# Layer 0 pre-mixer normalisation: the scalar engine makes two of the eight high-half chunks of `hh` from the moved activations

A Trainium2 kernel in raw Bass, reviewed for correctness before it was run.

## The reference

~~~python
import jax, jax.numpy as jnp
from jax import lax
import numpy as np
D_MODEL = 1024
BATCH = 1
SEQ = 128
DEPTH = 2
DEC_BATCH = 1
DEC_SEQ = 256
PAST_LEN = 128
GRID_W = 64
N_HEADS = 8
QK_NOPE = 64
QK_ROPE = 32
QK_DIM = QK_NOPE + QK_ROPE
V_DIM = 64
Q_LORA = 384
KV_LORA = 256
ROPE_THETA = 10000.0
Q_BLOCK = 128
LRU_WIDTH = 1024
LRU_BLOCKS = 8
LRU_BW = LRU_WIDTH // LRU_BLOCKS
CONV_W = 4
LRU_C = 8.0
FF_HIDDEN = -(-8 * D_MODEL // (3 * 256)) * 256
N_MOD = 6
EPS = 1e-6
OFF_KV = Q_LORA
OFF_KR = OFF_KV + KV_LORA
OFF_LX = OFF_KR + QK_ROPE
OFF_LG = OFF_LX + LRU_WIDTH
OFF_MG = OFF_LG + LRU_WIDTH
IN_COLS = OFF_MG + 2 * D_MODEL
kernel_name = "hybrid_mla_rglru_diffusion_step"
def rms_norm(x, g):
    xf = x.astype(jnp.float32)
    y = xf * lax.rsqrt(jnp.mean(xf * xf, axis=-1, keepdims=True) + EPS)
    return (y * g.astype(jnp.float32)).astype(x.dtype)
def axial_rope_tables(n_tokens):
    rows = n_tokens // GRID_W
    row = jnp.repeat(jnp.arange(rows, dtype=jnp.float32), GRID_W)
    col = jnp.tile(jnp.arange(GRID_W, dtype=jnp.float32), rows)
    n_freq = QK_ROPE // 4
    inv = ROPE_THETA ** (-jnp.arange(n_freq, dtype=jnp.float32) / n_freq)
    ang = jnp.concatenate([row[:, None] * inv, col[:, None] * inv], axis=-1)
    return jnp.cos(ang), jnp.sin(ang)
def apply_rope(x, cos, sin):
    half = QK_ROPE // 2
    x1 = x[..., :half].astype(jnp.float32)
    x2 = x[..., half:].astype(jnp.float32)
    return jnp.concatenate([x1 * cos - x2 * sin, x1 * sin + x2 * cos], axis=-1).astype(x.dtype)
def attend(q, k, v):
    b, lq, h, dk = q.shape
    nb = lq // Q_BLOCK
    qb = jnp.swapaxes(q.reshape(b, nb, Q_BLOCK, h, dk), 0, 1)
    scale = dk ** -0.5
    def block(qi):
        s = jnp.einsum("bqhd,bkhd->bhqk", qi, k, preferred_element_type=jnp.float32) * scale
        p = jax.nn.softmax(s, axis=-1).astype(v.dtype)
        return jnp.einsum("bhqk,bkhd->bqhd", p, v)
    o = lax.map(block, qb)
    return jnp.swapaxes(o, 0, 1).reshape(b, lq, h * v.shape[-1])
def centred_conv(x, w, b):
    L = x.shape[1]
    xp = jnp.pad(x, ((0, 0), (CONV_W // 2, CONV_W - 1 - CONV_W // 2), (0, 0)))
    out = b
    for t in range(CONV_W):
        out = out + xp[:, t:t + L] * w[t]
    return out
def block_diag(x, w, b):
    bsz, L, _ = x.shape
    y = jnp.einsum("blnd,nde->blne", x.reshape(bsz, L, LRU_BLOCKS, LRU_BW), w)
    return y.reshape(bsz, L, LRU_WIDTH) + b
def rg_lru_direction(x, w_rg, b_rg, w_ig, b_ig, lam, h0, reverse):
    r = jax.nn.sigmoid(block_diag(x, w_rg, b_rg).astype(jnp.float32))
    i = jax.nn.sigmoid(block_diag(x, w_ig, b_ig).astype(jnp.float32))
    log_a = -LRU_C * jax.nn.softplus(-lam.astype(jnp.float32)) * r
    a = jnp.exp(log_a)
    u = jnp.sqrt(-jnp.expm1(2.0 * log_a)) * i * x.astype(jnp.float32)
    def step(h, au):
        a_t, u_t = au
        h = a_t * h + u_t
        return h, h
    h_last, hs = lax.scan(step, h0.astype(jnp.float32),
                          (jnp.swapaxes(a, 0, 1), jnp.swapaxes(u, 0, 1)), reverse=reverse)
    return jnp.swapaxes(hs, 0, 1), h_last
def mixer(h, p, latent, ckv_ctx, krope_ctx, hf0, hb0):
    b, L, _ = h.shape
    proj = h @ p["w_in"]
    q_lat = proj[..., :OFF_KV]
    kv_lat = proj[..., OFF_KV:OFF_KR]
    k_rope = proj[..., OFF_KR:OFF_LX]
    lru_x = proj[..., OFF_LX:OFF_LG]
    lru_gate = proj[..., OFF_LG:OFF_MG]
    merge = proj[..., OFF_MG:]
    q = (rms_norm(q_lat, p["g_q"]) @ p["w_q_up"]).reshape(b, L, N_HEADS, QK_DIM)
    q_nope, q_rope = q[..., :QK_NOPE], q[..., QK_NOPE:]
    ckv = rms_norm(kv_lat, p["g_kv"])
    if latent:
        cos, sin = axial_rope_tables(L)
        q_rope = apply_rope(q_rope, cos[:, None, :], sin[:, None, :])
        k_rope = apply_rope(k_rope, cos, sin)
        ckv_keys = jnp.concatenate([ckv, ckv_ctx.astype(ckv.dtype)], axis=1)
        krope_keys = jnp.concatenate([k_rope, krope_ctx.astype(k_rope.dtype)], axis=1)
    else:
        ckv_keys, krope_keys = ckv, k_rope
    lk = ckv_keys.shape[1]
    kv = (ckv_keys @ p["w_kv_up"]).reshape(b, lk, N_HEADS, QK_NOPE + V_DIM)
    k = jnp.concatenate([kv[..., :QK_NOPE],
                         jnp.broadcast_to(krope_keys[:, :, None, :], (b, lk, N_HEADS, QK_ROPE))], axis=-1)
    v = kv[..., QK_NOPE:]
    q = jnp.concatenate([q_nope, q_rope], axis=-1)
    y_mla = attend(q, k, v) @ p["w_o_mla"]
    xc = centred_conv(lru_x, p["conv_w"], p["conv_b"])
    hf_seq, hf = rg_lru_direction(xc, p["w_rg"][0], p["b_rg"][0], p["w_ig"][0], p["b_ig"][0],
                                  p["lru_lambda"][0], hf0, False)
    hb_seq, hb = rg_lru_direction(xc, p["w_rg"][1], p["b_rg"][1], p["w_ig"][1], p["b_ig"][1],
                                  p["lru_lambda"][1], hb0, True)
    y_lru = ((hf_seq + hb_seq).astype(h.dtype) * jax.nn.gelu(lru_gate)) @ p["w_o_lru"]
    gates = jax.nn.sigmoid(merge.astype(jnp.float32)).astype(h.dtype)
    y = (gates[..., :D_MODEL] * y_mla + gates[..., D_MODEL:] * y_lru) @ p["w_out"]
    return y, ckv, k_rope, hf, hb
def swiglu(h, p):
    gu = h @ p["w_ffn_in"]
    return (jax.nn.silu(gu[..., :FF_HIDDEN]) * gu[..., FF_HIDDEN:]) @ p["w_ffn_out"]
def layer(x, mod, p, latent, ckv_ctx, krope_ctx, hf0, hb0):
    sh1, sc1, g1, sh2, sc2, g2 = jnp.split(mod, N_MOD, axis=-1)
    h = rms_norm(x, p["g_pre_mix"]) * (1.0 + sc1) + sh1
    y, ckv, krope, hf, hb = mixer(h, p, latent, ckv_ctx, krope_ctx, hf0, hb0)
    x = x + g1 * rms_norm(y, p["g_post_mix"])
    h = rms_norm(x, p["g_pre_ffn"]) * (1.0 + sc2) + sh2
    x = x + g2 * rms_norm(swiglu(h, p), p["g_post_ffn"])
    return x, ckv, krope, hf, hb
def setup_inputs(seed: int = 0) -> dict:
    key = jax.random.key(seed)
    ks = jax.random.split(key, 40)
    def nrm(k, shape, scale):
        return jax.random.normal(k, shape, jnp.float32) * scale
    a0 = jax.random.uniform(ks[30], (DEPTH, 2, LRU_WIDTH), jnp.float32, 0.9, 0.999)
    s0 = a0 ** (1.0 / LRU_C)
    lam = jnp.log(s0) - jnp.log1p(-s0)
    return {
        "x_prompt": nrm(ks[0], (BATCH, SEQ, D_MODEL), 1.0),
        "x_sample": nrm(ks[1], (DEC_BATCH, DEC_SEQ, D_MODEL), 1.0),
        "cache_ckv": nrm(ks[2], (DEC_BATCH, DEPTH, PAST_LEN, KV_LORA), 1.0),
        "cache_krope": nrm(ks[3], (DEC_BATCH, DEPTH, PAST_LEN, QK_ROPE), 1.0),
        "state_lru_fwd": nrm(ks[4], (DEC_BATCH, DEPTH, LRU_WIDTH), 0.5),
        "state_lru_bwd": nrm(ks[5], (DEC_BATCH, DEPTH, LRU_WIDTH), 0.5),
        "c": nrm(ks[6], (DEC_BATCH, D_MODEL), 1.0),
        "c_ctx": nrm(ks[7], (D_MODEL,), 1.0),
        "w_mod": nrm(ks[8], (DEPTH, D_MODEL, N_MOD * D_MODEL), 0.5 * D_MODEL ** -0.5),
        "b_mod": nrm(ks[9], (DEPTH, N_MOD * D_MODEL), 0.1),
        "g_pre_mix": 1.0 + nrm(ks[10], (DEPTH, D_MODEL), 0.05),
        "g_post_mix": 1.0 + nrm(ks[11], (DEPTH, D_MODEL), 0.05),
        "g_pre_ffn": 1.0 + nrm(ks[12], (DEPTH, D_MODEL), 0.05),
        "g_post_ffn": 1.0 + nrm(ks[13], (DEPTH, D_MODEL), 0.05),
        "w_in": nrm(ks[14], (DEPTH, D_MODEL, IN_COLS), D_MODEL ** -0.5),
        "g_q": 1.0 + nrm(ks[15], (DEPTH, Q_LORA), 0.05),
        "w_q_up": nrm(ks[16], (DEPTH, Q_LORA, N_HEADS * QK_DIM), Q_LORA ** -0.5),
        "g_kv": 1.0 + nrm(ks[17], (DEPTH, KV_LORA), 0.05),
        "w_kv_up": nrm(ks[18], (DEPTH, KV_LORA, N_HEADS * (QK_NOPE + V_DIM)), KV_LORA ** -0.5),
        "w_o_mla": nrm(ks[19], (DEPTH, N_HEADS * V_DIM, D_MODEL), (N_HEADS * V_DIM) ** -0.5),
        "conv_w": nrm(ks[20], (DEPTH, CONV_W, LRU_WIDTH), CONV_W ** -0.5),
        "conv_b": nrm(ks[21], (DEPTH, LRU_WIDTH), 0.02),
        "w_rg": nrm(ks[22], (DEPTH, 2, LRU_BLOCKS, LRU_BW, LRU_BW), LRU_BW ** -0.5),
        "b_rg": nrm(ks[23], (DEPTH, 2, LRU_WIDTH), 0.1),
        "w_ig": nrm(ks[24], (DEPTH, 2, LRU_BLOCKS, LRU_BW, LRU_BW), LRU_BW ** -0.5),
        "b_ig": nrm(ks[25], (DEPTH, 2, LRU_WIDTH), 0.1),
        "lru_lambda": lam,
        "w_o_lru": nrm(ks[26], (DEPTH, LRU_WIDTH, D_MODEL), LRU_WIDTH ** -0.5),
        "w_out": nrm(ks[27], (DEPTH, D_MODEL, D_MODEL), D_MODEL ** -0.5),
        "w_ffn_in": nrm(ks[28], (DEPTH, D_MODEL, 2 * FF_HIDDEN), D_MODEL ** -0.5),
        "w_ffn_out": nrm(ks[29], (DEPTH, FF_HIDDEN, D_MODEL), FF_HIDDEN ** -0.5),
    }
def reference(x_prompt, x_sample, cache_ckv, cache_krope, state_lru_fwd, state_lru_bwd, c, c_ctx,
              w_mod, b_mod, g_pre_mix, g_post_mix, g_pre_ffn, g_post_ffn, w_in, g_q, w_q_up, g_kv,
              w_kv_up, w_o_mla, conv_w, conv_b, w_rg, b_rg, w_ig, b_ig, lru_lambda, w_o_lru, w_out,
              w_ffn_in, w_ffn_out):
    def params(l):
        return {"g_pre_mix": g_pre_mix[l], "g_post_mix": g_post_mix[l], "g_pre_ffn": g_pre_ffn[l],
                "g_post_ffn": g_post_ffn[l], "w_in": w_in[l], "g_q": g_q[l], "w_q_up": w_q_up[l],
                "g_kv": g_kv[l], "w_kv_up": w_kv_up[l], "w_o_mla": w_o_mla[l], "conv_w": conv_w[l],
                "conv_b": conv_b[l], "w_rg": w_rg[l], "b_rg": b_rg[l], "w_ig": w_ig[l], "b_ig": b_ig[l],
                "lru_lambda": lru_lambda[l], "w_o_lru": w_o_lru[l], "w_out": w_out[l],
                "w_ffn_in": w_ffn_in[l], "w_ffn_out": w_ffn_out[l]}
    x = x_prompt
    bp = x_prompt.shape[0]
    zeros_state = jnp.zeros((bp, LRU_WIDTH), jnp.float32)
    ckvs, kropes, hfs, hbs = [], [], [], []
    for l in range(DEPTH):
        mod_ctx = jax.nn.silu(c_ctx) @ w_mod[l] + b_mod[l]
        x, ckv, krope, hf, hb = layer(x, mod_ctx, params(l), False, None, None, zeros_state, zeros_state)
        ckvs.append(ckv)
        kropes.append(krope)
        hfs.append(hf)
        hbs.append(hb)
    y_prompt = x
    new_ckv = jnp.stack(ckvs, axis=1).astype(x_prompt.dtype)
    new_krope = jnp.stack(kropes, axis=1).astype(x_prompt.dtype)
    new_lru_fwd = jnp.stack(hfs, axis=1).astype(x_prompt.dtype)
    new_lru_bwd = jnp.stack(hbs, axis=1).astype(x_prompt.dtype)
    x = x_sample
    for l in range(DEPTH):
        mod_lat = (jax.nn.silu(c) @ w_mod[l] + b_mod[l])[:, None, :]
        x, _, _, _, _ = layer(x, mod_lat, params(l), True, cache_ckv[:, l], cache_krope[:, l],
                              state_lru_fwd[:, l], state_lru_bwd[:, l])
    y_sample = x
    return (y_prompt, y_sample, new_ckv, new_krope, new_lru_fwd, new_lru_bwd)
_drawn_inputs = setup_inputs
def setup_inputs(seed=0):
    import zlib
    import numpy as np
    out = dict(_drawn_inputs(seed))
    spreads = {}
    factors = {'cache_ckv': 4.0, 'cache_krope': 7.963, 'g_post_ffn': 2.8, 'g_q': 8.0, 'b_rg': 3.504}
    for name, (base, spread) in spreads.items():
        noise = np.random.default_rng([zlib.crc32(name.encode()), seed]).standard_normal(out[name].shape)
        drawn = base * np.exp(spread * noise) if base else spread * noise
        out[name] = __import__('jax').numpy.asarray(drawn.astype(out[name].dtype))
    for name, factor in factors.items():
        out[name] = (out[name] * factor).astype(out[name].dtype)
    return out
~~~

## The kernel before

This version passed the check below.

Parts that the change does not touch are left out, as marked.

~~~python
from contextlib import ExitStack
import numpy as np
import concourse.bass as bass
from concourse import mybir
P = 128
D = 1024
DEPTH = 2
PAST = 128
HEADS = 8
NOPE, ROPE, VD = 64, 32, 64
QK = NOPE + ROPE
QL, KVL = 384, 256
LRU = 1024
FF = 2816
NMOD = 6
GRID_W = 64
EPS = 1e-6
TP, TS = 128, 256
T = TP + TS
TK = T + PAST
C = D // P
FC = FF // P
QC, KC = QL // P, KVL // P
OFF_KV = QL
OFF_KR = OFF_KV + KVL
OFF_LX = OFF_KR + ROPE
OFF_LG = OFF_LX + LRU
OFF_MG = OFF_LG + LRU
SCALE = float(QK) ** -0.5
TINY = 1e-30
F = mybir.dt.float32
FR = mybir.dt.float32r
ALU = mybir.AluOpType
ACT = mybir.ActivationFunctionType
AX = mybir.AxisListType
EXP_LN = "natural_log_exp_and_others"
GROUPS = ((0, slice(0, TP)), (1, slice(TP, T)))
ROWS_A = {}
ROWS_B = {}
# ... lines 40 to 47 left out
NA = sum(k for _, k in ROWS_A.values())
NB = sum(k for _, k in ROWS_B.values())
MODS = ((6, "qk", "st_qkv"), (7, "gg1", "small"), (8, "m2a", "outs"), (9, "m1a", "outs"), (4, "m1b", None), (5, "ol1", None))
SUMMED = (10, 0, 2)
LATE = (6, 8)
EARLY = 4
SUM_AT = {(f"fi{1 + q * 5 // 4 // 4}", q * 5 // 4 % 4): ((EARLY, *SUMMED)[q // C], q % C) for q in range(4 * C)}
SUM_AT.update({("fo", 4 + q): (LATE[q // C], q % C) for q in range(2 * C)})
HOSTED = {host: r for r, host, _ in MODS}
PARTIAL = {r: i % 2 for i, (r, _, _) in enumerate(MODS)}
GAINS = {"mix": (4, 5), "ffn": (10, 11)}
TILES = (1, 2, 0)
NEXT = range(4)
FIRST = ((0, 2), (1, 3))
# ... lines 62 to 64 left out
def plan_loads():
    loads = []
    def mod(r, quarters):
        for i in quarters:
            loads.append(Load(("mod", r), 2, 512, False, [("rows", "w_mod", 2 * i, 2, r * 512, 512, 0)]))
# ... lines 70 to 118 left out
LOADS = plan_loads()
RAW = 3
SPL = 5
MODR = 2
SPLIT = [n for n, x in enumerate(LOADS) if x.split]
MODL = [n for n, x in enumerate(LOADS) if not x.split]
SIDX = {n: i for i, n in enumerate(SPLIT)}
MIDX = {n: i for i, n in enumerate(MODL)}
assert len(SPLIT) % RAW == 0 and len(SPLIT) % SPL == 0 and len(MODL) % MODR == 0, (len(LOADS), len(SPLIT))
def of_job(job):
    return [n for n, x in enumerate(LOADS) if x.job == job]
def pieces(load, dst, src):
    size = load.kc * load.cols
    if load.job[:2] not in ("qn", "kv"):
# ... lines 133 to 156 left out
def program(nc, A, plan):
    new_plan = {}
    with ExitStack() as ctx:
        def sb(name, shape, dt=F):
            return ctx.enter_context(nc.sbuf_tensor(name, shape, dt))
        def sem(name):
            return ctx.enter_context(nc.semaphore(name))
# ... lines 164 to 176 left out
        REGION = 2 * FC * T * 4
# ... lines 178 to 228 left out
        TB = T * 4
# ... lines 230 to 259 left out
        TURNED = slice(NOPE, QK)
# ... lines 261 to 263 left out
        ROWS = {which: [nc.alloc_sbuf_tensor_at(f"{name}_{which}", [P, 2, P], F, offset=at + 1024 * i)
                        for i, name in enumerate(("gain_bias", "gain_post", "gain_row"))]
                for which, at in (("mix", arena_at + keys_at), ("ffn", act_at))}
        GAIN = {"mix": gain_mix, "ffn": gain_ffn}
# ... lines 268 to 270 left out
        EARLY_ROWS = [region(f"early_{name}", 36 * TB + 8 * D + 1024 * i, [P, 2, P])
                      for i, name in enumerate(("gain_bias", "gain_post", "gain_row"))]
        late_sums = nc.alloc_sbuf_tensor_at("late_mod_sums", [P, 2, D], F, offset=act_at + 4096)
        gain_rows_out = nc.dram_tensor("gain_rows_out", [2 * DEPTH, 2, D], F, kind="Internal").ap()
# ... lines 275 to 280 left out
        ps = [ctx.enter_context(nc.psum_tensor(f"bank{i}", [P, 512], F)) for i in range(8)]
# ... lines 282 to 291 left out
        PE, AC, VE, GP = tensor_done, scalar_done, vector_done, gpsimd_done
# ... lines 293 to 367 left out
        def _(sp):
# ... lines 369 to 381 left out
            for l in range(DEPTH):
# ... lines 383 to 385 left out
                def vector_rows(l):
# ... lines 387 to 389 left out
                    for dst, rows in ((rows_a, ROWS_A), (rows_b, ROWS_B)):
                        for name, (r0, k) in rows.items():
# ... lines 392 to 396 left out
                            else:
                                src = src[l:l + 1, :].rearrange("a (n p) -> (a n) p", p=P)
                            sp.dma_start(dst[r0:r0 + k, :], src).then_inc(*rows_full.step(by=16))
                    rows_full.also("all", layer=l)
                def gain_inputs(which):
# ... lines 402 to 476 left out
                for n, load in enumerate(LOADS):
# ... lines 478 to 516 left out
                    for part in load.parts:
# ... lines 518 to 523 left out
                        else:
                            _, name, d, n0, o = part
                            dst = slot[:, o:o + 256].rearrange("p (n e) -> p n e", e=P)
                            src = A[name][l:l + 1, d, n0:n0 + 2, :, :]
                            sp.dma_start(dst, src.rearrange("a n k e -> k (a n) e")).then_inc(*full.step(by=16))
                    full.also("load", n)
            for a in TILES:
# ... lines 531 to 573 left out
        def _(pe):
# ... lines 575 to 591 left out
            for l in range(DEPTH):
# ... lines 593 to 595 left out
                def banks_free(job):
                    for (s, *label), prev in reads_before(job):
                        pe.wait_ge(*at(s, *label, prev=prev))
                def split_job(job, high, low, ready=None, ready_high=None, groups=None, after=None, between=None, bank_free=None):
                    if bank_free is None:
                        banks_free(job)
# ... lines 602 to 692 left out
                def gain_sums(which, job):
# ... lines 694 to 710 left out
                    ins.then_inc(*PE.step("gain_sums", which))
                def token_job(job, high, low, ready, after, begin_b, behind_first=None):
                    loads = of_job(job)
                    pairs = len(loads) // 2
# ... lines 715 to 758 left out
                def turn_first(lp, pre, job):
# ... lines 760 to 771 left out
                    for c in range(4):
                        if c < 2:
                            pe.wait_ge(*atp(VE, "sample", pre, c))
                        turned(atp, pre, job, c, (0,), "turned", layer=lp)
                    turn_next(lp, pre, job, 4)
                def turn_next(lp, pre, job, c):
                    atp = in_layer(lp)
                    pe.wait_ge(*atp(VE, "hfull", pre, c - (4 if c < 6 else 2)))
                    turned(atp, pre, job, c, TILES, "turned", layer=lp)
                def turn_between(lp, pre, job, places):
# ... lines 782 to 785 left out
                def first_product(half, i):
                    r = FIRST[half][i]
                    pe.wait_ge(start_mod[r], 16)
                    if half == 1:
                        pe.wait_ge(*at(AC, "moved", 2 + i))
                    o = ps[(2, 4)[half] + i]
                    for k in range(C):
# ... lines 793 to 814 left out
                if l == 0:
# ... lines 816 to 825 left out
                    def late_turned(c):
                        pe.wait_ge(*at(AC, "moved", (c - 4, c - 2)[c > 5]))
                        first_turned(at, c, range(3), "turned")
                    late_turned(4)
# ... lines 830 to 833 left out
                    late_turned(7)
                    split_job("lx0", hh, hl, ready=(VE, "h", "mix"), ready_high=(AC, "hh", "mix"), between=opening_between)
                else:
                    split_job("lx0", hh, hl, ready=(VE, "h", "mix"), ready_high=(AC, "hh", "mix"), between=turn_between(l, "mix", "fo", {3: (5,), 11: (6,), 15: (7,)}))
                split_job("lx1", hh, hl)
                def gate_block(c):
                    n = of_job(f"gates{c // 4}")[c % 4 // 2]
# ... lines 841 to 872 left out
                def keys():
# ... lines 874 to 881 left out
                    tail = slice(P - ROPE, P)
                    nc.tensor.matmul(bank("small", 2)[:, 0:T], rep[tail, :], qkv[tail, 5, :], start=True, stop=True)
                    nc.tensor.matmul(bank("small", 3)[:, 0:TS], reprot[tail, :], qkv[tail, 5, TP:T], start=True, stop=True
                                     ).then_inc(*PE.step("krot"))
                def rows_out():
# ... lines 887 to 891 left out
                    for k in range(KC):
                        nc.tensor.transpose(bank("outs", 0)[:, k * P:k * P + P], qkv[:, QC + k, 0:TP], ident[:, :])
                    nc.tensor.transpose(bank("outs", 1)[:, 0:P], qkv[:, QC + KC, 0:TP], ident[:, :])
                    nc.tensor.transpose(bank("outs", 2)[0:2 * C, 0:P], hst[:, :, :].rearrange("p d c -> p (d c)"), ident[:, :]
                                        ).then_inc(*PE.step("outs"))
                    if l + 1 < DEPTH:
                        pe.wait_ge(*in_layer(l + 1)(rows_full, "all"))
                        nc.tensor.transpose(bank("outs", 3)[:, 0:NA], rows_a[0:NA, :], ident[0:NA, 0:NA])
                        nc.tensor.transpose(bank("outs", 3)[:, NA:NA + NB], rows_b[0:NB, :], ident[0:NB, 0:NB]
                                            ).then_inc(*PE.step("par_next"))
                split_job("qk", hh, hl, between=gates_between(0, (5, 11, 17, 23)))
                split_job("kr", hh, hl, groups=[slice(0, P), slice(160 - P, 160)])
                split_job("gg0", hh, hl)
                split_job("gg1", hh, hl, between=gates_between(1, (5, 11, 17, 23)))
                split_job("m2a", hh, hl, between=once(15, latent_norms))
                split_job("m2b", hh, hl)
                split_job("m1a", hh, hl, between=once(20, keys))
                split_job("m1b", hh, hl, between=once(20, rows_out))
                for j in range(2):
                    job = f"qn{j}"
# ... lines 912 to 1047 left out
                def attention_steps(first):
# ... lines 1049 to 1057 left out
                    return between
                split_job("ol0", hh, hl, ready=(VE, "lru_low"), ready_high=(AC, "lru_high"), between=attention_steps(0))
                attention_step(12)
                split_job("ol1", hh, hl, between=attention_steps(13), bank_free=(VE, "mix_lru"))
                merged_first()
                split_job("om1", oh, ol)
                token_job("wo", hh, hl, "mix_low", {0: lambda: gain_sums("mix", "wo")} if l == 0 else {}, lambda: pe.wait_ge(*at(VE, "mix", 5)))
                turn_first(l, "ffn", "wo")
                for j in range(FC // 2):
                    split_job(f"fi{j}", hh, hl, ready=(VE, "h", "ffn") if j == 0 else None, ready_high=(AC, "hh", "ffn"),
                              between=turn_between(l, "ffn", "wo", {3: (5,), 11: (6,), 15: (7,)}) if j == 0 else None,
                              after={1: early_sums_out} if j == 5 and l + 1 < DEPTH else None)
                def output_sums():
                    gain_sums("ffn", "fo")
# ... lines 1072 to 1078 left out
        def _(ac):
# ... lines 1080 to 1086 left out
            for l in range(DEPTH):
# ... lines 1088 to 1090 left out
                def highs(job, i, ahead=0, layer=l):
                    upto = layer * len(SPLIT) + SIDX[of_job(job)[i]] + ahead
                    while made[0] <= upto:
# ... lines 1094 to 1098 left out
                        for high, w in pieces(LOADS[n], wh[m % SPL], raw[m % RAW]):
                            nc.scalar.activation(high, w, ACT.Copy).then_inc(*AC.step())
                        AC.also("high", n, layer=lm)
                        made[0] += 1
                def square(src, col, *label, layer=l):
                    if used[0] >= 3:
                        ac.wait_ge(AC.sem, used[1][-3])
                    nc.scalar.activation(squares_out[used[0] % 3], src, ACT.Square, accum_out=ss[:, col:col + 1]
                                         ).then_inc(*AC.step(*label, layer=layer))
                    used[0] += 1
                    used[1].append(AC.count)
                def sum_bias(col, bias):
                    ac.wait_ge(*last(l, AC))
                    nc.scalar.activation(ss[:, bias:bias + 1], ss[:, col:col + 1], ACT.Identity, scale=1.0 / D, bias=epsc[:, 0:1]
                                         ).then_inc(*AC.step())
                def root(col, bias, out, *label, layer=l):
                    ac.wait_ge(*last(l, AC))
                    nc.scalar.activation(ss[:, out:out + 1], ss[:, col:col + 1], ACT.Ln, scale=1.0 / D, bias=ss[:, bias:bias + 1]
                                         ).then_inc(*AC.step())
                    ac.wait_ge(*last(l, AC))
                    nc.scalar.activation(ss[:, out:out + 1], ss[:, out:out + 1], ACT.Exp, scale=-0.5).then_inc(*AC.step(*label, layer=layer))
                def y_square(job, post, a, h):
                    ac.wait_ge(*at(PE, job, a, h))
                    square(token_bank(job, a, h)[:, :], 2 * a + h, "ysq", post, a, h)
                    if h == 0:
                        sum_bias(2 * a, 12 + a)
                    else:
                        root(2 * a + 1, 12 + a, 18 + a, "y_root", post, a)
                def x_square(ready, pre, lp, a, h):
                    if ready is not None:
                        ac.wait_ge(*ready)
                    by_vector = a == 0 and ready is not None
                    square(x[:, a, 512 * h:512 * h + 512], 6 + 2 * a + h, *(("first_half", pre) if by_vector and h == 0 else ()), layer=lp)
                    if h == 0:
                        if not by_vector:
                            sum_bias(6 + 2 * a, 15 + a)
                    else:
                        if by_vector:
                            ac.wait_ge(*in_layer(lp)(VE, "first_half", pre))
                        root(7 + 2 * a, 15 + a, 21 + a, "x_root", pre, a, layer=lp)
                        if ready is None:
                            ac.wait_ge(*last(l, AC))
                            nc.scalar.activation(rstd[:, P * a:P * a + P], ident[:, :], ACT.Copy, scale=ss[:, 21 + a:22 + a]
                                                 ).then_inc(*AC.step("diag", a))
                def seam(job, post, pre, lp, next_job):
                    def y(a, h):
                        y_square(job, post, a, h)
                    def xs(a, h):
                        if pre is not None:
                            x_square(at(VE, "x", post, a, h), pre, lp, a, h)
                    for a, h in ((1, 0), (1, 1)):
                        y(a, h)
                    xs(1, 0)
                    xs(1, 1)
                    y(2, 0)
                    y(2, 1)
                    xs(2, 0)
                    y(0, 0)
                    xs(2, 1)
                    y(0, 1)
                    xs(0, 0)
                    xs(0, 1)
                    if pre is not None:
                        highs(next_job, 1, layer=lp)
                        act_highs(pre, lp, next_job, {1: 2, 4: 3})
                def act_highs(pre, lp, next_job, after):
                    atp = in_layer(lp)
                    for c in range(C):
                        ac.wait_ge(*atp(VE, "hfull", pre, c))
                        nc.scalar.activation(hh[:, c, :], t[c % 2][:, :], ACT.Copy).then_inc(*AC.step("hh", pre, c, layer=lp))
                        if c in after:
                            highs(next_job, after[c], layer=lp)
                def inverse_root(which, src, n, dst=rstd):
                    nc.scalar.activation(dst[:, :], src[:, 0:T], ACT.Ln, scale=1.0 / n, bias=epsc[:, 0:1]
                                         ).then_inc(*AC.step("rs", which))
                    ac.wait_ge(*last(l, AC))
                    nc.scalar.activation(dst[:, :], dst[:, :], ACT.Exp, scale=-0.5).then_inc(*AC.step("rstd", which))
                def make_high(dst, src, label, *out):
                    ac.wait_ge(*label)
                    nc.scalar.activation(dst, src, ACT.Copy).then_inc(*AC.step(*out))
                if l == 0:
                    nc.scalar.preload_act_table_set(EXP_LN)
                    ac.wait_ge(start_load, 16 * 3)
                    for a in range(3):
                        ac.wait_ge(start_x[min(a, 1)], 16)
                        for h in range(2):
                            x_square(None, "mix", 0, a, h)
                    for c in range(6):
                        if c == 5:
                            highs("lx0", 0)
                        ac.wait_ge(*at(PE, "turned", "mix", c))
                        nc.scalar.activation(qkv[:, c, :], turn_bank("fo", c)[:, 0:T], ACT.Copy).then_inc(*AC.step("moved", c))
                    act_highs("mix", 0, "lx0", {1: 1, 3: 2, 5: 3})
                ac.wait_ge(*at(VE, "abslam"))
                nc.scalar.activation(lam[0][:, :], lam[1][:, :], ACT.Exp, scale=-1.0).then_inc(*AC.step("explam"))
                highs("lx1", 0)
                ac.wait_ge(*at(VE, "onelam"))
                nc.scalar.activation(lam[1][:, :], lam[2][:, :], ACT.Ln).then_inc(*AC.step("lnlam"))
                highs("lx1", 3)
                def conv_centre(b):
                    for c in range(4 * b, 4 * b + 4):
                        ac.wait_ge(*at(PE, f"lx{b}", c % 4))
                        nc.scalar.activation(xc[:, c, :], bank(f"lx{b}", c % 4)[:, 0:T], ACT.Identity,
                                             scale=par_col("conv_w", 2 * C + c), bias=par_col("conv_b", c)
                                             ).then_inc(*AC.step("conv", c))
                conv_centre(0)
                highs("qk", 0)
                make_high(xch[:, 0, :], xc[:, 0, :], at(VE, "conv", 0), "xc_high", 0)
                highs("gates0", 0)
                make_high(xch[:, 1, :], xc[:, 1, :], at(VE, "conv", 1), "xc_high", 1)
                highs("qk", 1)
                conv_centre(1)
                highs("qk", 2)
                def gate_input_high(c):
                    ac.wait_ge(*at(PE, "gate", c - 2, 3))
                    make_high(xch[:, c % 2, :], xc[:, c, :], at(VE, "conv", c), "xc_high", c)
                def lru_gates(b, after):
                    for j in range(4):
                        c = 4 * b + j
                        if b == 1:
                            ac.wait_ge(*at(VE, "scan", c - 4))
                        for q in range(4):
                            ac.wait_ge(*at(PE, "gate", c, q))
                            dst = (r_ if q < 2 else i_)[:, q % 2, j, :]
                            nc.scalar.activation(dst, bank(f"gate{c}", q)[:, 0:T], ACT.Sigmoid,
                                                 bias=par_col("b_rg" if q < 2 else "b_ig", C * (q % 2) + c)
                                                 ).then_inc(*AC.step())
                        AC.also("gate", c)
                        ac.wait_ge(*last(l, AC))
                        for d in range(2):
                            nc.scalar.activation(tau[:, d, j, :], r_[:, d, j, :], ACT.Tanh,
                                                 scale=decay[:, C * d + c:C * d + c + 1]).then_inc(*AC.step())
                        AC.also("tau", c)
                        if c + 2 < (6, 8)[b]:
                            gate_input_high(c + 2)
                        highs(*after[j])
                def lru_coefficients(b, after):
                    nc.scalar.preload_act_table_set(EXP_LN)
                    ac.wait_ge(*last(l, AC))
                    order = [(j, d) for j in range(4) for d in range(2)]
                    for e in range(len(order) + 2):
                        if e < len(order):
# ... lines 1241 to 1243 left out
                            if e >= 2:
                                ac.wait_ge(*at(VE, "squared_root", c - 1, d))
                            nc.scalar.activation(t[e % 2][:, :], r_[:, d, j, :], ACT.Exp, scale=ndecay2[:, k:k + 1]).then_inc(*AC.step())
                            nc.scalar.activation(r_[:, d, j, :], r_[:, d, j, :], ACT.Exp, scale=ndecay[:, k:k + 1]
                                                 ).then_inc(*AC.step("a", c, d))
                        if e >= 2 and e % 2 == 0:
                            j = e // 2 - 1
                            c = 4 * b + j
                            ac.wait_ge(*at(VE, "squared_root", c, 1))
                            nc.scalar.activation(tau[:, :, j, :], tau[:, :, j, :], ACT.Ln, bias=epsc[:, 1:2]).then_inc(*AC.step())
                            ac.wait_ge(*last(l, AC))
                            nc.scalar.activation(tau[:, :, j, :], tau[:, :, j, :], ACT.Exp, scale=0.5).then_inc(*AC.step("root", c))
                        if e in after:
                            highs(*after[e])
                        if b == 0 and e in (2, 3):
                            latents(e + 2)
# ... lines 1260 to 1263 left out
                def latents(c):
                    job, b = ("qk", c) if c < 4 else ("kr", c - 4)
                    ac.wait_ge(*at(PE, job, b))
                    if c < 5:
                        nc.scalar.activation(latent_sq[c], bank(job, b)[:, 0:T], ACT.Square).then_inc(*AC.step("sqq", c))
                    nc.scalar.activation(qkv[:, c, :], bank(job, b)[:, 0:T], ACT.Copy).then_inc(*AC.step("qkv", c))
                lru_gates(0, (("gates0", 1), ("qk", 3), ("kr", 0), ("kr", 2)))
                for c in range(4):
# ... lines 1272 to 1274 left out
                for c in range(4):
                    ac.wait_ge(*at(PE, "gg0", c))
                    nc.scalar.activation(ybuf[:, c, :], bank("gg0", c)[:, 0:T], ACT.Copy).then_inc(*AC.step("gate_input", c))
                highs("gg1", 1)
                lru_gates(1, (("gates1", 1), ("gates1", 1), ("gg1", 3), ("m2a", 0)))
# ... lines 1280 to 1295 left out
                for k in range(QC):
                    make_high(qnh[:, k, :], qkv[:, k, :], at(VE, "qfull_c", k), "qn_high", k)
                highs("m1a", 1)
                for k in range(KC):
                    make_high(ch[:, k, 0:T], qkv[:, QC + k, :], at(VE, "ckv_full", k), "ckv_high", k)
                merge("m2b", m2, 4, "m2")
                highs("m1b", 0)
                ac.wait_ge(*at(PE, "cache"))
                for k in range(KC):
                    nc.scalar.activation(ch[:, k, T:TK], bank("small", 0)[:, k * P:k * P + P], ACT.Copy).then_inc(*AC.step())
                AC.also("cache_high")
                highs("m1b", 1)
                merge("m1a", m1, 0, "m1")
                highs("qn0", 0)
                ac.wait_ge(*at(PE, "outs"))
                nc.scalar.activation(out_c[:, :], bank("outs", 0)[:, 0:KVL], ACT.Copy).then_inc(*AC.step())
                nc.scalar.activation(out_k[:, :], bank("outs", 1)[:, P - ROPE:P], ACT.Copy).then_inc(*AC.step())
                nc.scalar.activation(out_h[:, :], bank("outs", 2)[0:2 * C, 0:P], ACT.Copy).then_inc(*AC.step("outs"))
                highs("qn1", 1)
                merge("m1b", m1, 4, "m1")
                def lru_highs(chunks):
                    for c in chunks:
                        make_high(hh[:, c, :], t[c % 2][:, :], at(VE, "lru_full", c), "lru_high", c)
                highs("kv", 0)
                lru_highs(range(0, 2))
                highs("kv", 1)
                ac.wait_ge(*at(VE, "ckv", KC - 1))
                for j in range(2):
                    for g in range(3):
                        ac.wait_ge(*at(PE, "qn", 3 * j + g))
                        if g < 2:
                            for e in range(2):
                                nc.scalar.activation(qt(4 * j + 2 * g + e)[0:NOPE, :], bank(f"qn{j}", g)[NOPE * e:NOPE * e + NOPE, 0:T],
                                                     ACT.Copy, scale=SCALE).then_inc(*AC.step())
                            AC.also("qn", 3 * j + g)
                        else:
                            nc.scalar.activation(sq[2 + j][:, :], bank(f"qn{j}", g)[:, 0:T], ACT.Copy, scale=SCALE
                                                 ).then_inc(*AC.step("qn", 3 * j + g))
                    lru_highs((range(2, 5), range(5, 7))[j])
                nc.scalar.preload_act_table_set(EXP_LN)
                for g in range(4):
# ... lines 1337 to 1341 left out
                    for e in range(2):
                        nc.scalar.activation(kt[0:NOPE, 2 * g + e, :], bank("kn", g)[NOPE * e:NOPE * e + NOPE, :], ACT.Copy
                                             ).then_inc(*AC.step())
                    AC.also("kn", g)
                for g in range(4):
                    ac.wait_ge(*at(PE, "vv", g))
                    nc.scalar.activation(vv[:, g, :], bank("vv", g)[:, :], ACT.Copy).then_inc(*AC.step("vv", g))
                highs("ol0", 1)
                def turned(s):
# ... lines 1351 to 1354 left out
                    else:
                        ac.wait_ge(*at(GP, "query_prompt", 4 * s + 3))
                    nc.scalar.activation(sq[2 + s % 2][:, 0:n * P], bank("attn", 2)[:, 0:n * P], ACT.Copy
                                         ).then_inc(*AC.step("pt", s))
                def out_high(g):
                    ac.wait_ge(*at(PE, "values", 6 * g + 5))
                    nc.scalar.activation(oh[:, g, :], bank("attn", 3)[:, 0:T], ACT.Copy).then_inc(*AC.step("o_high", g))
                for s in range(24):
                    n = TP if head_tile(s)[1] == 0 else TK - TP
                    ac.wait_ge(*at(VE, "max", s))
                    if s >= 2:
                        ac.wait_ge(*at(PE, "turn", s - 2))
                        ac.wait_ge(*at(VE, "probs", s - 2))
                    nc.scalar.activation(sq[s % 2][:, 0:n], bank("attn", s % 2)[:, 0:n], ACT.Exp, bias=negmax[:, s % 2:s % 2 + 1],
                                         accum_out=psums[:, s % 2:s % 2 + 1]).then_inc(*AC.step("exp", s))
                    if s >= 1:
# ... lines 1371 to 1382 left out
                for c in range(C):
                    make_high(hh[:, c, :], ybuf[:, c, :], at(VE, "mix", c), "mix_high", c)
                    if c in (3, 5):
                        highs("wo", (c + 1) // 2)
# ... lines 1387 to 1405 left out
                if l + 1 < DEPTH:
                    highs("lx0", 0, layer=l + 1)
                    seam("fo", "ffn", "mix", l + 1, "lx0")
                else:
                    seam("fo", "ffn", None, None, None)
        @block.vector
        def _(ve):
# ... lines 1413 to 1416 left out
            for l in range(DEPTH):
# ... lines 1418 to 1462 left out
                def mod_partial(r):
                    if not runs(l, "mod", r):
                        VE.also("partial", r)
                        return
# ... lines 1467 to 1472 left out
                def mod_result(r):
                    if not runs(l, "mod", r):
                        VE.also("mod", r)
                        return
                    ve.wait_ge(*at(PE, "fold", r))
                    if r == 7:
                        ve.wait_ge(*at(AC, "cache_high"))
                    elif r in (8, 9):
                        ve.wait_ge(*at(AC, "outs"))
                    rows = mod[:, 4 * r:4 * r + 4, :]
                    for g, o in enumerate(fold_tiles(r)):
                        nc.vector.tensor_reduce(rows[:, g, :], o.rearrange("p (q m) -> p m q", q=4)[:, 0:2, :], AX.X, ALU.add
                                                ).then_inc(*VE.step())
                    own()
                    bias = par[:, 4 * r:4 * r + 4].rearrange("p (g a) -> p g a", a=1).to_broadcast([P, 4, 2])
                    nc.vector.tensor_tensor(rows, rows, bias, ALU.add).then_inc(*VE.step("mod", r))
                def next_rows_out():
                    ve.wait_ge(*at(PE, "next_sums"))
# ... lines 1491 to 1494 left out
                def turned_mods(turned, r):
                    rows = turned.rearrange("p (b m) -> p b m", b=4)[:, :, 0:8].rearrange("p b (r g) -> p r b g", g=2)
                    bias = par[:, 4 * r:4 * r + 16].rearrange("p (r b a) -> p r b a", b=4, a=1).to_broadcast([P, 4, 4, 2])
                    nc.vector.tensor_tensor(mod[:, 4 * r:4 * r + 16, :].rearrange("p (r b) g -> p r b g", b=4), rows, bias, ALU.add
                                            ).then_inc(*VE.step())
                def next_mods():
# ... lines 1501 to 1505 left out
                def gain_rows(which, job):
                    bias, post, row = ROWS[which]
                    ve.wait_ge(*at(gain_full, "inputs", which))
                    ve.wait_ge(*at(PE, "gain_sums", which))
                    sums = bank(f"{job}_b", 2)[:, 0:2 * P].rearrange("p (h n) -> p h n", h=2)
                    nc.vector.tensor_tensor(row[:, :, :], sums, bias[:, :, :], ALU.add).then_inc(*VE.step())
                    own()
                    nc.vector.tensor_tensor(row[:, :, :], row[:, :, :], post[:, :, :], ALU.mult).then_inc(*VE.step("gain_rows", which))
                def early_rows():
                    bias, post, row = EARLY_ROWS
                    ve.wait_ge(*at(gain_full, "early_inputs"))
                    for i in range(2):
                        ve.wait_ge(*at(PE, "fi5", i))
                        nc.vector.tensor_tensor(row[:, i, :], bank("fi5", i)[:, T:512], bias[:, i, :], ALU.add).then_inc(*VE.step())
                    own()
                    nc.vector.tensor_tensor(row[:, :, :], row[:, :, :], post[:, :, :], ALU.mult).then_inc(*VE.step("early_rows"))
                def vec2(name):
                    return par_cols(name).rearrange("p (g a) -> p g a", a=1).to_broadcast([P, C, 2])
                def gain(dst, m, name, label, chunks=slice(0, C)):
                    own()
                    nc.vector.scalar_tensor_tensor(out=dst[:, chunks, :], in0=mod[:, m * C + chunks.start:m * C + chunks.stop, :], scalar=1.0,
                                                   in1=vec2(name)[:, chunks, :], op0=ALU.add, op1=ALU.mult).then_inc(*VE.step(*label))
                def shifted(pre, lp, job, dst_scale, shift, c, g):
                    toks = GROUPS[g][1]
                    src = qkv[:, c, :] if (pre, lp) == ("mix", 0) and c < 6 else turn_bank(job, c)
                    nc.vector.tensor_scalar(t[c % 2][:, toks], src[:, toks], dst_scale[:, c, g:g + 1],
                                            mod[:, shift * C + c, g:g + 1], ALU.mult, ALU.add).then_inc(*VE.step())
                def normalise(pre, lp, job, next_job, dst_scale, shift, after, chunks=range(C), early=()):
                    atp = in_layer(lp)
                    def low(c):
                        ve.wait_ge(*atp(AC, "hh", pre, c))
                        nc.vector.tensor_tensor(hl[:, c, :], t[c % 2][:, :], hh[:, c, :].bitcast(F), ALU.subtract
                                                ).then_inc(*VE.step("h", pre, c, layer=lp))
                    own()
                    for c in early:
                        ve.wait_ge(*atp(PE, "turn_sample", pre, c))
                        shifted(pre, lp, job, dst_scale, shift, c, 1)
                        VE.also("sample", pre, c, layer=lp)
                    if early:
                        scaled(pre, lp, 0)
                    for c in chunks:
                        ve.wait_ge(*(atp(AC, "moved", c) if (pre, lp) == ("mix", 0) and c < 6 else atp(PE, "turned", pre, c)))
                        if c >= 2:
                            own()
                        for g in range(2):
                            if g == 0 or c not in early:
                                shifted(pre, lp, job, dst_scale, shift, c, g)
                        VE.also("hfull", pre, c, layer=lp)
                        if c > chunks[0]:
# ... lines 1555 to 1595 left out
                def first_mods(half):
# ... lines 1597 to 1600 left out
                    def added(i):
# ... lines 1602 to 1604 left out
                        o = ps[(1, 4)[half]][:, 8 * i:8 * i + 8].rearrange("p (g c) -> p g c", c=2)
                        nc.vector.tensor_tensor(mod[:, 4 * r:4 * r + 4, :], o, bias, ALU.add).then_inc(*VE.step())
                    copied(0)
                    if half == 0:
# ... lines 1609 to 1667 left out
                def scans(c, j):
# ... lines 1669 to 1678 left out
                    for g, toks in GROUPS:
                        init = 0.0 if g == 0 else par_col("state_lru_bwd", c)
                        nc.vector.tensor_tensor_scan(tau[:, 1, j, toks][:, ::-1], r_[:, 1, j, toks][:, ::-1],
                                                     i_[:, 1, j, toks][:, ::-1], init, ALU.mult, ALU.add).then_inc(*VE.step())
                    own()
                    nc.vector.tensor_copy(hst[:, 0, c:c + 1], lruh[:, c, TP - 1:TP]).then_inc(*VE.step())
# ... lines 1685 to 1959 left out
_INS = ["x_prompt", "x_sample", "cache_ckv", "cache_krope", "state_lru_fwd", "state_lru_bwd", "c", "c_ctx", "w_mod", "b_mod",
        "g_pre_mix", "g_post_mix", "g_pre_ffn", "g_post_ffn", "w_in", "g_q", "w_q_up", "g_kv", "w_kv_up", "w_o_mla",
        "conv_w", "conv_b", "w_rg", "b_rg", "w_ig", "b_ig", "lru_lambda", "w_o_lru", "w_out", "w_ffn_in", "w_ffn_out"]
_OUTS = [("y_prompt", (1, TP, D)), ("y_sample", (1, TS, D)), ("new_ckv", (1, DEPTH, TP, KVL)),
         ("new_krope", (1, DEPTH, TP, ROPE)), ("new_lru_fwd", (1, DEPTH, LRU)), ("new_lru_bwd", (1, DEPTH, LRU))]
def constants():
# ... lines 1966 to 1970 left out
    ang = np.tile(ang.T, (2 * P // ROPE, 1))
# ... lines 1972 to 1977 left out
    return {"ident": np.eye(P, dtype=np.float32), "rot": np.kron(np.eye(k, dtype=np.float32), turn),
            "rep": np.tile(np.eye(ROPE, dtype=np.float32), (k, k)), "reprot": np.tile(turn, (k, k)),
            "fold": np.tile(np.eye(32, 2, dtype=np.float32), (P // 32, 1)), "cos": np.cos(ang).astype(np.float32), "sin": np.sin(ang).astype(np.float32)}
def tensors(nc, arrays):
    A = {n: nc.dram_tensor(f"in_{n}", a.shape, F, kind="ExternalInput").ap() for n, a in arrays.items()}
    A.update({n: nc.dram_tensor(f"out_{n}", shape, F, kind="ExternalOutput").ap() for n, shape in _OUTS})
# ... lines 1984 to 1996 left out
~~~

## The change

In layer 0 the scalar engine used to wait for the vector engine's `hfull` before copying each chunk of `t` into the rounded high half `hh`. For chunks 0 and 4, the first chunk of each half of the scale rows, it now applies scale and shift itself: an Identity activation reads the moved chunk in `qkv`, with `scale1` as scale and the `mod` row as bias. `hh` for those chunks then waits only for `moved` and `scale1`, so the high product of `lx0` can start earlier. The vector engine still computes `t` and takes `hl = t - hh`, so the two halves still sum to `t`.

~~~diff
--- before.py
+++ after.py
@@ -1160,13 +1160,20 @@
                     xs(0, 1)
                     if pre is not None:
                         highs(next_job, 1, layer=lp)
                         act_highs(pre, lp, next_job, {1: 2, 4: 3})
-                def act_highs(pre, lp, next_job, after):
+                def high_of(src, dst_scale, shift, pre, lp, c, g):
+                    toks = GROUPS[g][1]
+                    nc.scalar.activation(hh[:, c, toks], src[:, toks], ACT.Identity, scale=dst_scale[:, c, g:g + 1],
+                                         bias=mod[:, shift * C + c, g:g + 1]).then_inc(*AC.step(*(("hh", pre, c) if g == 0 else ()), layer=lp))
+                def act_highs(pre, lp, next_job, after, made_of=()):
                     atp = in_layer(lp)
                     for c in range(C):
-                        ac.wait_ge(*atp(VE, "hfull", pre, c))
-                        nc.scalar.activation(hh[:, c, :], t[c % 2][:, :], ACT.Copy).then_inc(*AC.step("hh", pre, c, layer=lp))
+                        if c in made_of:
+                            made_of[c](c)
+                        else:
+                            ac.wait_ge(*atp(VE, "hfull", pre, c))
+                            nc.scalar.activation(hh[:, c, :], t[c % 2][:, :], ACT.Copy).then_inc(*AC.step("hh", pre, c, layer=lp))
                         if c in after:
                             highs(next_job, after[c], layer=lp)
                 def inverse_root(which, src, n, dst=rstd):
                     nc.scalar.activation(dst[:, :], src[:, 0:T], ACT.Ln, scale=1.0 / n, bias=epsc[:, 0:1]
@@ -1187,9 +1194,14 @@
                         if c == 5:
                             highs("lx0", 0)
                         ac.wait_ge(*at(PE, "turned", "mix", c))
                         nc.scalar.activation(qkv[:, c, :], turn_bank("fo", c)[:, 0:T], ACT.Copy).then_inc(*AC.step("moved", c))
-                    act_highs("mix", 0, "lx0", {1: 1, 3: 2, 5: 3})
+                    def moved_high(c):
+                        ac.wait_ge(*at(AC, "moved", c))
+                        ac.wait_ge(*at(VE, "scale1", c // 4))
+                        for g in (1, 0):
+                            high_of(qkv[:, c, :], scale1, 0, "mix", 0, c, g)
+                    act_highs("mix", 0, "lx0", {1: 1, 3: 2, 5: 3}, {0: moved_high, 4: moved_high})
                 ac.wait_ge(*at(VE, "abslam"))
                 nc.scalar.activation(lam[0][:, :], lam[1][:, :], ACT.Exp, scale=-1.0).then_inc(*AC.step("explam"))
                 highs("lx1", 0)
                 ac.wait_ge(*at(VE, "onelam"))
~~~

## The check

The check is the build for the chip, then a run in the instruction-level simulator with its race detector on. The run must end, and the outputs must be finite and agree with the reference within bounds. The ways it can end:

A. it passes
B. a data race: two accesses to the same memory (SBUF, PSUM or DRAM) that nothing orders, a PSUM bank conflict among them
C. a semaphore race: a wait that different increments can meet, or an increment or clear that is not ordered with a wait and can change what the wait sees
D. deadlock or hang: instructions wait on each other for ever, whether the build finds the cycle, the simulator stops, or the run times out
E. NaN or inf turns up in an output or on the way
F. wrong values: finite, but they differ from the reference by more than the check allows
G. a read of memory that was never written or still holds another tile's data, or an access out of bounds
H. the build refuses the kernel: no space, an operand or instruction that the hardware rules do not allow, or a check of the builder such as low-precision accumulation
I. the chip stops the program with an error

## The review, before the run

**Numerics.** `t` comes from a VectorE `tensor_scalar` (mult, then add), while `hh` now comes from an activation that rounds the affine step once. They may differ by a last bit before rounding. `low` still computes `t - hh` from the actual `hh`, so `hh + hl` still represents `t`. Safe.

**Operands.** `dst_scale[:, c, g:g + 1]` and `mod[:, shift * C + c, g:g + 1]` are [P, 1]. `conv_centre` already uses Identity with column scale and bias. `toks` covers 128 + 256 columns, so both groups fill the chunk. Safe.

**Counts.** `high_of` makes two increments. Group 1 goes first without a label, and group 0 goes second with `("hh", pre, c)`. A wait on the label therefore covers both halves. An empty label with `layer=` already occurs in `square`. Safe.

**`qkv`.** `moved_high` waits for `at(AC, "moved", c)`, the engine's own write. The later overwrite by `latents` is far behind several `last(l, AC)` waits. Safe.

**`mod` and `scale1`.** `FIRST` gives rows 0 and 2 to half 0, and rows 1 and 3 to half 1, so `c // 4` picks the right half for both scale and shift. This needs the shift row to be added before the `scale1` label. `gain` begins with `own()`, which supports that, but the body of `first_mods` is not fully visible.

**Deadlock.** Chunk 4 on ACT waits for `scale1` 1. That depends on the second first-product, which waits for `moved` 2 and 3, and these were issued before any `hh`. VE also needs `hh` 0 to 3, which precede chunk 4 on ACT. No cycle.

**`t`, the place of least trust.** VE writes `t[c % 2]` in `shifted` and reads it again in `low(c)`. The only wait inside `low` is `ve.wait_ge(*atp(AC, "hh", pre, c))`.

Before the change, ACT waited for `hfull` c before making `hh` c. VE's wait on `hh` c thus also proved that VE's own write of `t` had completed. The path was `shifted` → `hfull` → `hh` → `low`.

For chunks 0 and 4 that path is cut. `hh` now depends on `scale1` and `moved`, both of which precede the write of `t`. What remains must come from `own()`:

- Chunk 4: at trip 5, `if c >= 2:` runs `own()` before `shifted(5)`. That covers the writes of `t[0]` from trip 4, so `low(4)` is ordered.
- Chunk 0: the `own()` before the loop precedes the write. Trip 0 writes `t[0]` in two instructions. Trip 1 waits for `moved` 1 and skips `own()` because `c` is 1, then writes `t[1]`. `low(0)` then waits for `hh` 0 and reads `t[0]`. None of these waits implies `hfull` 0.

VE's read of `t[0]` in `low(0)` is therefore unordered against VE's own write. The Trainium skill's VectorE page says the drain between DVE ops does not make a same-engine read-after-write safe. It also says one intervening op hid the effect on silicon, and here two `shifted` instructions intervene.

The kernel's own habits suggest that distance does not satisfy the detector. `square` waits for its own write of three uses earlier before reusing a scratch buffer. `own()` at `c >= 2` guards a same-engine reuse of `t`. `moved_high` waits on its own engine's `moved`.

An `own()` in a hidden line at trip 0 could close the gap. The visible lines show none, and the change touches only the ACT side.

**Reuse of `t` by later chunks.** ACT no longer reads `t` for chunks 0 and 4. `low(0)` before trip 2 is covered by `own()`. Safe.

**Readers of `hh`.** PE waits on the `hh` labels and VE waits in `low`. The next layer's writes to `mod` and `scale1` come after VE has waited for these `hh` steps. Safe.

Chances: A 0.20, B 0.68, C 0.02, D 0.02, E 0.01, F 0.02, G 0.01, H 0.03, I 0.01.

Forecast: B

## The result

The version failed with a data race.

~~~text
RaceCondition: Single-core race (core 0)
READ(t0) without proper synchronization with prior op WRITE(t0) which is DVE instruction #8, but this READ is only synchronized with DVE instructions through #7.
Prior Instruction I-12167 : DVE TensorScalarPtr wait:S[scalar_done]>=20 out=[dt.float32@t0_set:[[384, 128], [1, 128]]] in=[dt.float32@qkv_set:[[2304, 128], [1, 128]], dt.float32@scale1_set:[[16, 128], [1, 1]], dt.float32@mod_set:[[96, 128], [1, 1]]] op0=AluOpType.mult reverse0=False op1=AluOpType.add reverse1=False apply_transpose=False is_tensor_scalar_addr=False is_scalar_tensor_tensor=False is_tensor_tensor_scan=False negate_second_output=False  update:S[vector_done]++1
Current Instruction I-12173 : DVE TensorTensor wait:S[scalar_done]>=28 out=[dt.float32r@act_low_50_set:[[3072, 128], [1, 384]]] in=[dt.float32@t0_set:[[384, 128], [1, 384]], dt.float32@act_high_49_set:[[3072, 128], [1, 384]]] op=AluOpType.subtract  update:S[vector_done]++1
~~~

## The repair

A later version passed the same check. Against the failing version:

~~~diff
--- before.py
+++ after.py
@@ -1540,18 +1540,19 @@
                 def shifted(pre, lp, job, dst_scale, shift, c, g):
                     toks = GROUPS[g][1]
                     src = qkv[:, c, :] if (pre, lp) == ("mix", 0) and c < 6 else turn_bank(job, c)
                     nc.vector.tensor_scalar(t[c % 2][:, toks], src[:, toks], dst_scale[:, c, g:g + 1],
                                             mod[:, shift * C + c, g:g + 1], ALU.mult, ALU.add).then_inc(*VE.step())
                 def normalise(pre, lp, job, next_job, dst_scale, shift, after, chunks=range(C), early=()):
                     atp = in_layer(lp)
                     def low(c):
                         ve.wait_ge(*atp(AC, "hh", pre, c))
+                        ve.wait_ge(*atp(VE, "hfull", pre, c))
                         nc.vector.tensor_tensor(hl[:, c, :], t[c % 2][:, :], hh[:, c, :].bitcast(F), ALU.subtract
                                                 ).then_inc(*VE.step("h", pre, c, layer=lp))
                     own()
                     for c in early:
                         ve.wait_ge(*atp(PE, "turn_sample", pre, c))
                         shifted(pre, lp, job, dst_scale, shift, c, 1)
                         VE.also("sample", pre, c, layer=lp)
                     if early:
                         scaled(pre, lp, 0)
~~~

## Why

**The fault.** `low(c)` makes the low half with one VectorE `tensor_tensor` that reads `t[c % 2]` and `hh`. Its only wait was `ve.wait_ge(*atp(AC, "hh", pre, c))`. The same engine had written `t[c % 2]` earlier, in the two `tensor_scalar` instructions that the two calls of `shifted` issue. No wait in `low` names those writes directly.

Before the change the order came through ScalarE. VectorE wrote `t` and recorded `hfull`. ScalarE waited for `hfull` and then made `hh`. VectorE waited for `hh`, so its own writes were proved complete as a side effect.

The change removes the middle link for chunks 0 and 4. `moved_high` waits for `at(AC, "moved", c)` and `at(VE, "scale1", c // 4)`, and `high_of` reads `qkv`. Both events precede the write of `t`, so `hh` now says nothing about `t`.

**How the message arises.** The prior instruction writes 128 columns of `t0`, which is group 0, and waits for `scalar_done` >= 20. The current one subtracts over 384 columns of `t0` and waits for >= 28.

The gap of eight can be counted:
- If `moved` 0 is step 20, `moved` 1 to 4 are 21 to 24.
- `highs("lx0", 0)` at `c == 5` takes 25, if it makes one piece.
- `moved` 5 is 26.
- The two `high_of` activations for chunk 0 are 27 and 28, and the second carries the `hh` label.

So the read is `low(0)`, and its wait is met by the new activations. Between 20 and 28 no ScalarE step waits for a write of `t`.

The group 0 write is DVE instruction #8, and the read is ordered only through #7. This agrees with an `own()` that stands before the loop and with a `scale1` made before it. Trip 1 adds nothing, because `own()` inside the loop runs only under `if c >= 2:`. The group 1 write of trip 0 has the same gap, though the message names only the group 0 write.

**The repair.** The one added line, `ve.wait_ge(*atp(VE, "hfull", pre, c))`, cures the fault. `VE.also("hfull", pre, c, layer=lp)` is recorded after both groups have been issued, so the wait covers both writes of `t`. It is a real semaphore wait between producer and consumer, so it does more than silence the detector. It cannot block for ever, since the awaited increments belong to earlier instructions of the same queue. For chunks still copied from `t` it is redundant, because `hh` already implies `hfull`.

The repair leaves the ScalarE side as the change made it. `high_of`, the group order (1, 0) and the `scale1` wait therefore stand in a version that passed.

**Not settled.** Chunk 4 loses the same link. The `own()` of trip 5 should order `low(4)`, but the bodies of `own()` and of `if c > chunks[0]:` are among the left-out lines, and the failing run reported only one pair. Whether an `own()` at `c == 1` alone would have sufficed is not run.

## On a chip

The Trainium skill's VectorE page says the drain between two DVE ops does not make a same-engine read-after-write safe, so a stale `t` would put wrong values into `hl`. The same page reports that one intervening DVE op removed the staleness in the cases it measured, and the two `shifted` instructions of trip 1 appear to stand between, so visible harm here is doubtful; no chip run is shown.

## The review in hindsight

The review named the right letter, buffer, chunk and pair of instructions. The deciding step was to ask what the old wait had proved beyond its own subject: "VE's wait on `hh` c thus also proved that VE's own write of `t` had completed." It then looked for a substitute and found that trip 1 "skips `own()` because `c` is 1". The tool's "through #7" against a write at #8 agrees with its statement that the last `own()` precedes the write.

It also treated distance correctly. It noted the two intervening instructions and used the kernel's own same-engine waits (`square`, `own()` at `c >= 2`) as the sign that distance does not count as order.

One small looseness: the number of instructions between the write and `low(0)`, and the cover that `own()` gives chunk 4, rest on left-out lines. The review states both as fact. Neither affected the result.

## What to carry to other kernels

When a change makes a producer start from earlier data, list everything its consumers learned through the old wait, including the completion of the consumer's own writes. A wait on another engine's label orders an engine behind its own earlier write only if that label depends on the write. When the round trip is shortened, add an explicit wait on the write itself, and look hardest at the first trips, where guards such as `if c >= 2:` skip the usual fence.
